# A change to a kernel

A Trainium2 kernel in raw Bass. Each change is traced through the code before it is run; then its result is given, and at the end why.

## The inputs

From the reference program:

~~~python
D_MODEL = 1024
BATCH = 1
SEQ = 512
DEPTH = 1
HEAD_DIM = 64
D_ATTN = D_MODEL // 2
D_RWKV = D_MODEL - D_ATTN
D_MIX = D_ATTN + D_RWKV
N_ATTN_HEADS = D_ATTN // HEAD_DIM
N_RWKV_HEADS = D_RWKV // HEAD_DIM
DILATED_BRANCHES = ((128, 1), (512, 4), (2048, 16))
Q_BLOCK = 128
LORA_DECAY = 32
LORA_AAA = 32
LORA_MV = 32
LORA_GATE = 96
D_FF = 4 * D_MODEL
NORM_EPS = 1e-6
GN_EPS = 64e-5
N_SHIFT = 3 * D_RWKV + LORA_DECAY + LORA_AAA + LORA_GATE
N_COLS_FIRST = 3 * D_ATTN + N_SHIFT
N_COLS_REST = N_COLS_FIRST + LORA_MV
N_ATTN_HEADS_2 = 8
ATTN_WIDTH = N_ATTN_HEADS_2 * HEAD_DIM
POOL_WIDTH = D_MODEL - ATTN_WIDTH
POOL_WINDOWS = (2, 4, 8, 16)
N_POOL_GROUPS = len(POOL_WINDOWS)
POOL_GROUP = POOL_WIDTH // N_POOL_GROUPS
IN_WIDTH = 3 * ATTN_WIDTH + POOL_WIDTH
MOBA_BLOCK = 256
MOBA_TOPK = 3
QUERY_CHUNK = 32
D_FF_2 = 4 * D_MODEL
EPS = 1e-6
_drawn_inputs = setup_inputs
def setup_inputs(seed=0):
    out = dict(first_inputs(seed))
    for name, value in second_inputs(seed + 1).items():
        if name != "x":
            out[name + "_2"] = value
    return out
def setup_inputs(seed=0):
    import zlib
    import numpy as np
    out = dict(_drawn_inputs(seed))
    spreads = {}
    factors = {'decay_up': 4.921,
     'aaa_a0': 3.62,
     'gn_w': 3.133,
     'gn_b': 8.0,
     'norm_mix_2': 7.107,
     'pool_scale_2': 21.851,
     'norm_mlp_2': 19.055,
     'norm_final_2': 7.401}
    for name, (base, spread) in spreads.items():
        noise = np.random.default_rng([zlib.crc32(name.encode()), seed]).standard_normal(out[name].shape)
        drawn = base * np.exp(spread * noise) if base else spread * noise
        out[name] = __import__('jax').numpy.asarray(drawn.astype(out[name].dtype))
    for name, factor in factors.items():
        out[name] = (out[name] * factor).astype(out[name].dtype)
    return out
~~~

## The kernel

This version passes the check below. Parts that the changes do not touch are left out, as marked.

~~~python
from contextlib import ExitStack
import numpy as np
import concourse.bass as bass
from concourse import mybir
F32 = mybir.dt.float32
F32R = mybir.dt.float32r
I32 = mybir.dt.int32
ALU = mybir.AluOpType
ACT = mybir.ActivationFunctionType
AX = mybir.AxisListType.X
P = 128
S = 512
# ... lines 13 to 15 left out
H = 8
N = 64
HP = H // 2
# ... lines 19 to 22 left out
CH = 64
# ... lines 24 to 35 left out
    at = 0
# ... lines 37 to 44 left out
def program(nc, a, out):
    with ExitStack() as ctx:
# ... lines 47 to 54 left out
        with ExitStack() as s:
            r = held(s)
            Z1 = r("Z1", [P, 2, 2, S])
            first_KA = r("first_KA", [P, 2, HP, 2, CH])
# ... lines 59 to 62 left out
            r("w_raw_rest", [P, KT * GW - 4 * HP * CH - 10 * H])
# ... lines 64 to 91 left out
        with ExitStack() as s:
            r = held(s)
            LA, KA, KG, Vb, Rm = [], [], [], [], []
            for n in range(2):
                LA.append(r(f"LA{n}", [P, 2, HP, 2, CH]))
                KA.append(r(f"KA{n}", [P, 2, HP, 2, CH]))
            for n in range(2):
                KG.append(r(f"KG{n}", [P, H, 2 * N]))
                Vb.append(r(f"Vb{n}", [P, H, N]))
                Rm.append(r(f"Rm{n}", [P, H, CH]))
# ... lines 102 to 116 left out
        with ExitStack() as s:
            r = held(s)
            qkT = r("qkT", [P, 2 * HP, S])
            Vn = r("Vn", [P, TT, 512])
            krkv = r("krkv", [P, 4 * HP, S])
            bh = r("bh", [P, HP, S])
            dC = r("dC", [P, HP, S // CH])
            lmask = r("lmask", [P, 1 + len(LEVELS), CH])
            tri = r("tri", [P, 2, CH])
            identc = r("identc", [P, CH])
            with ExitStack() as s3:
                r3 = held(s3)
                zraw = r3("zraw", [P, 2, S + 1])
                lora_up = r3("lora_up", [P, 3, 512])
                xwa = r3("xwa", [P, S])
                xag = r3("xag", [P, S])
                starts = r3("starts", [P, S])
# ... lines 134 to 140 stand in the diff
                btb = r3("btb", [P, HP, P])
                ktn = r3("ktn", [P, H, N])
                btn = r3("btn", [P, H, N])
                ysq = r3("ysq", [P, H, N])
                var = r3("var", [P, H])
                yrs = r3("yrs", [P, H])
        with ExitStack() as s:
            r = held(s)
            r("below_masks", [P, 2 * HP * S])
            big_mask = r("big_mask", [P, 1 + len(LEVELS), P])
            big_tri = r("big_tri", [P, 2, P])
        with ExitStack() as s:
            r = held(s)
            r("below_attention", [P, 2 * HP * S + TT * 512])
            bias = r("bias", [P, H, S])
            m_hi = r("m_hi", [P, HP, S], F32R)
            m_lo = r("m_lo", [P, HP, S], F32R)
# ... lines 158 to 191 left out
        WU = tmp[:, 0:2, :].rearrange("q a (h n) -> q (a h) n", n=2 * N)
        Mt = tmp[:, 2:4, :].rearrange("q s (h n) -> q s h n", n=CH)
        Tm, Qm = (hsq[:, n, :].rearrange("q (h n) -> q h n", n=CH) for n in range(2))
        yc = rstd[:, :].rearrange("q (h n) -> q h n", n=N)
        first_LA = hn_odd[:, :].rearrange("q (e p a t) -> q e p a t", e=2, p=HP, a=2)
        LA = [first_LA, LA[1], LA[0], LA[1]]
        KA = [first_KA, KA[1], KA[0], KA[1]]
        Rm = [rstd[:, :].rearrange("q (h t) -> q h t", t=CH), Rm[1], Rm[0], Rm[1]]
        ps = ctx.enter_context(nc.psum_tensor("ps", [P, 8, S], F32))
        kap, rkv = krkv[:, 0:HP, :], krkv[:, HP:4 * HP, :]
        rk, vy = rkv[:, 0:2 * HP, :], rkv[:, 2 * HP:3 * HP, :]
        kr = krkv[:, 0:2 * HP, :].rearrange("q (a p) t -> q p a t", a=2)
        names = (
            "consts_built", "eps_built", "row_loaded", "gain_spread", "page_loaded", "page_turned", "par_ready", "lora_loaded", "wpool_loaded",
            "gain_loaded", "part_squared", "pre_ready", "sd_ready", "x_rows_ready", "hn_ready", "rows_turned", "slot_free",
            "yg_ready", "hhi_ready", "third_hi", "third_lo",
            "hlo_ready", "w_hi_ready", "w_lo_ready", "mm_done", "tile_evacuated", "shifted", "squared", "square_f32",
            "lora_act", "lora_hi", "lora_lo", "lora_mm", "lora_evacuated", "kk_sq", "kk_ss", "kk_norm",
            "cum_ready", "lx_ready", "decays_ready", "kk_ready", "prep_pool",
# ... lines 211 to 217 stand in the diff
            "wb_hi", "wb_lo", "half_hi", "half_lo", "d_hi", "s_sum", "u_ready", "c_added", "a_ready", "t_sum", "t_pool", "t_hi", "t_lo",
            "last_added", "last_square", "last_inverse", "last_rows", "out_ready", "stored",
        )
        sm = {n: sem(n) for n in names}
        w_in = [sem("w_in_even"), sem("w_in_odd")]
        x_in = [sem(f"x_in{c}") for c in range(TT)]
        blk = ctx.enter_context(nc.Block())
        def at(value, i=None, per=0):
            return value if i is None else i * per + value
        def cols(name, i=0, n=1):
            base = PAGE[name][0]
            if isinstance(i, int):
                return par[:, base + i:base + i + n]
            return par[:, bass.ds(i + base, n)]
        def block(t, i):
            return t.rearrange("p h (b t) -> p h b t", t=P)[:, :, i, :]
        def four(x, n=4):
            return x.unsqueeze(1).broadcast_to([P, n, P])
# ... lines 236 to 279 left out
        def rows(c):
            return slice(c * P, (c + 1) * P)
        def cols_of(g):
            return slice(g * GW, (g + 1) * GW)
        def landed(g):
            twice = (G_IN2 + n for n, (kind, p) in enumerate(IN2) if kind == "qk")
            return 16 * (g // 2 + 1 + sum(t <= g and t % 2 == g % 2 for t in twice))
        def half_step(tick):
            for p, t in enumerate(PAIR_AT):
# ... lines 289 to 298 left out
        def _(sp):
            def load(g, src, i=None, per=0, n=GW):
                if not (i is None and g < 2):
                    sp.wait_ge(sm["w_lo_ready"], at(g - 1, i, per))
                sp.dma_start(w_raw[:, g % 2, :, 0:n], src.rearrange("(k p) n -> p k n", p=P))\
# ... lines 304 to 306 left out
            def load_gain(dst, src):
                sp.dma_start(dst, src.broadcast_to([P, D])).then_inc(sm["gain_loaded"], 16)
# ... lines 309 to 315 left out
            for name, (row, n) in PAGE.items():
                if name.startswith("mu"):
                    start = {"mu": 0, "mu_wa": 1536, "mu_ag": 1568}[name]
                    src = a["mu_shift"][0, start:start + n * P].rearrange("(k p) -> k p", p=P)
                elif name == "r_k":
                    src = a[name].rearrange("o h n -> (o h n)").rearrange("(k p) -> k p", p=P)
                else:
                    src = a[name][0].rearrange("(k p) -> k p", p=P)
                sp.dma_start(page[row:row + n, :], src).then_inc(sm["page_loaded"], 16)
# ... lines 325 to 327 left out
            for m, src, row in ((0, "decay_up", 0), (1, "aaa_up", 32), (2, "gate_up", 32)):
                lines = a[src].shape[1]
                sp.wait_ge(sm["consts_built"], 2)
                sp.dma_start(lora_up[row:row + lines, m, :], a[src][0]).then_inc(sm["lora_loaded"], 16)
# ... lines 332 to 355 left out
            sp.wait_ge(sm["wu_done"], NB)
# ... lines 357 to 373 left out
            for n, (kind, p) in enumerate(IN2):
# ... lines 375 to 377 left out
                else:
                    sp.wait_ge(sm["w_lo_ready"], g - 1)
                    for k in range(2):
                        columns = slice(k * 512 + p * P, k * 512 + (p + 1) * P)
                        sp.dma_start(w_raw[:, g % 2, :, k * P:(k + 1) * P], w2[:, columns].rearrange("(k q) n -> q k n", q=P))\
                            .then_inc(w_in[g % 2], 16)
            for n in range(4):
                g, half, columns = G_OUT2 + n, (n + 1) % 2, slice(n // 2 * 512, n // 2 * 512 + 512)
# ... lines 386 to 400 left out
        def _(pe):
# ... lines 402 to 431 left out
            def product_natural(g, tile, then):
                for c in range(2):
                    pe.wait_ge(sm["w_lo_ready"], g + c + 1)
                    for b in range(2):
                        t = tile + 2 * c + b
                        pe.wait_ge(sm["tile_evacuated"], t - 3)
                        for q in range(2):
                            o = ps[:, t % 4, q * GW:(q + 1) * GW]
                            tok = slice((2 * b + q) * P, (2 * b + q + 1) * P)
# ... lines 441 to 447 left out
            def row_product(o, tok, g, hb, hi, lo, first, last, own=True, ks=range(KT)):
                for k in ks:
                    whi, wlo = w_hi[:, g % 2, k, :], w_lo[:, g % 2, k, :]
                    mm(o, hi[:, hb + k, tok], whi, start=first and own and k == ks[0], stop=False, skip_group_check=True)
                    mm(o, hi[:, hb + k, tok], wlo, start=False, stop=False, skip_group_check=True)
                    m = mm(o, lo[:, hb + k, tok], whi, start=False, stop=last and k == ks[-1], skip_group_check=True)
# ... lines 454 to 487 left out
            def half_tokens(n, o, w, half):
                for k in range(KT):
                    if k % 4 == 0:
                        pe.wait_ge(sm["hlo_ready"], H_NORM[n] + 4 * half + 3 + k // 4)
                    tok = slice(2 * half * P, 2 * (half + 1) * P)
# ... lines 493 to 515 left out
            def seven_products(b, q, u):
                g, tile, n = group(b, q, u), tile_at(b, q, u), seventh(b, q, u)
                low, high = slice(0, 2 * P), slice(2 * P, 4 * P)
                rhs = ((h_hi[:, 0:KH, low], h_lo[:, 0:KH, low]), (h_hi[:, KH:KT, low], h_lo[:, KH:KT, low]),
                       (th[:, 1, :, :], tl[:, 1, :, :]), (th[:, 0, :, :], tl[:, 0, :, :]), (th[:, 2, :, :], tl[:, 2, :, :]),
                       (h_hi[:, KH:KT, high], h_lo[:, KH:KT, high]), (th[:, 3, :, :], tl[:, 3, :, :]))
                def one(x, r, begin):
                    hi, lo = rhs[x]
                    o = region(b, q, u, r)
                    for k in range(KH):
                        whi, wlo = blocks(block_hi, u, x)[:, k, :], blocks(block_lo, u, x)[:, k, :]
                        mm(o, whi, hi[:, k, :], start=begin and k == 0, stop=False, skip_group_check=True)
                        mm(o, whi, lo[:, k, :], start=False, stop=False, skip_group_check=True)
                        m = mm(o, wlo, hi[:, k, :], start=False, stop=k == KH - 1, skip_group_check=True)
# ... lines 530 to 611 left out
            def lora(p):
# ... lines 613 to 616 left out
                c = slice(p * P, (p + 1) * P)
                lows = (slice(0, 32), slice(32, 64), slice(0, P))
                for some in ((0, 1), (2,)):
                    for n, (w, x) in enumerate(((up_hi, xl_hi), (up_hi, xl_lo), (up_lo, xl_hi))):
# ... lines 621 to 625 left out
                mm(ps[:, 7, :], ones64[:, :], hsq[:, 0, :], start=True, stop=True).then_inc(sm["kk_ss"], 1)
            def bonus_sum(p):
                pe.wait_ge(sm["bonus_in"], p + 1)
                mm(ps[:, 6, :], ones64[:, :], tmp[:, 1, :], start=True, stop=True).then_inc(sm["bonus_sum"], 1)
            def after_tile(g, j):
                n = 2 * (g - G_RKV) + j
                if 2 <= n <= HP + 1:
                    lora(n - 2)
                if g in PREP_IN:
                    (norm_sum, bonus_sum)[j](PREP_IN.index(g))
            for n in range(10):
                g, tile = G_RKV + n, T_RKV + 2 * n
                product(g, tile, [(tile + j) % 4 for j in range(2)], 0, h_hi, h_lo, between=lambda: after_tile(g, 0))
                after_tile(g, 1)
            def after(name, count):
                if count > 0:
                    pe.wait_ge(sm[name], count)
# ... lines 643 to 650 stand in the diff
                for p in range(HP):
                    for e, c in ((0, 0), (1, 1), (0, 1), (1, 0)):
                        m = mm(ps[half[c], bank(i) + e, p * P:(p + 1) * P], src[half[e], p, tok(i, c)], kr[half[e], p, :, tok(i, c)],
                               start=True, stop=True)
                        if p == HP - 1 and c != e:
                            m.then_inc(sm[done], 1)
            def turn_values(i):
                for p in range(HP):
                    m = mm(ps[:, bank(i), p * P:(p + 1) * P].rearrange("q (e n) -> q e n", e=2), vy[:, p, i * P:(i + 1) * P],
                           centre[:, :].rearrange("q (e n) -> q e n", e=2), start=True, stop=True)
                m.then_inc(sm["v_turned"], 1)
                for p in range(HP):
                    m = nc.tensor.transpose(ps[:, bank(i) + 1, p * P:(p + 1) * P], kap[:, p, i * P:(i + 1) * P], ident[:, :])
                m.then_inc(sm["kap_turned"], 1)
            def turn_keys(i):
                pe.wait_ge(sm["scaled"], 2 * i + 2)
                for p in range(HP):
                    m = nc.tensor.transpose(ps[:, 2, p * P:(p + 1) * P], ktb[:, p, :], ident[:, :])
                m.then_inc(sm["kt_turned"], 1)
                for p in range(HP):
                    m = nc.tensor.transpose(ps[:, 3, p * P:(p + 1) * P], btb[:, p, :], ident[:, :])
                m.then_inc(sm["bt_turned"], 1)
            def key_values(i):
                pe.wait_ge(sm["ka_masked"], 2 * i + 2)
                pe.wait_ge(sm["v_ready"], i + 1)
                pe.wait_ge(sm["kap_ready"], i + 1)
                after("kt_ready", i)
                after("bt_ready", i)
                for pair in (same_first[0:2], same_first[2:4]):
                    for p in range(HP):
                        for c, e in pair:
                            m = mm(ps[half[c], 2 + e, p * N:(p + 1) * N], KA[i][half[c], e, p, 0, :],
                                   Vb[i % 2][half[c], e * HP + p, :], start=True, stop=True)
                m.then_inc(sm["gv_done"], 1)
            nl = len(LEVELS)
# ... lines 686 to 692 stand in the diff
                pe.wait_ge(sm["t_ready"], n + 1)
                for pair in tiles(l):
                    for p in range(HP):
                        for c, e in pair:
                            h = e * HP + p
                            m = mm(ps[half[other(l, c, e)], e, p * CH:(p + 1) * CH], Mt[half[c], n % 2, h, :], Tm[half[c], h, :],
                                   start=True, stop=True)
                m.then_inc(sm["q_done"], 1)
            def update(i, l):
                n = nl * i + l
                pe.wait_ge(sm["q_ready"], n + 1)
                if l == 0:
                    pe.wait_ge(sm["r0_ready"], i + 1)
                else:
                    pe.wait_ge(sm["r_turned"], (nl - 1) * i + l)
                for pair in tiles(l):
                    for p in range(HP):
                        for c, e in pair:
                            h, x = e * HP + p, half[other(l, c, e)]
                            q, rm = Qm[x, h, :], Rm[i][x, h, :]
                            o = ps[half[c], e, 256 + p * CH:256 + (p + 1) * CH]
                            if l < nl - 1:
                                m = mm(o, rm, q, start=True, stop=True)
                            else:
                                m = mm(o, q, rm, start=True, stop=True)
                m.then_inc(sm["dt_done"], 1)
# ... lines 719 to 740 stand in the diff
                               start=True, stop=True)
                m.then_inc(sm["yt_done"], 1)
            def grow(i, b):
                if b == 2:
                    pe.wait_ge(sm["yt_ready"], i + 1)
                for p in range(HP):
                    for c, e in ((0, 0), (1, 1), (0, 1), (1, 0)):
                        h = e * HP + p
                        mm(ps[half[e], b + c, p * N:(p + 1) * N], ktn[half[c], h, :], Vb[i % 2][half[c], h, :],
                           start=p == 0, stop=False, skip_group_check=True)
# ... lines 751 to 776 stand in the diff
                if i + 1 < NB:
                    local_outputs(i, b)
# ... lines 779 to 785 stand in the diff
                pe.wait_ge(sm["yn_ready"], i + 1)
                for p in range(HP):
                    m = nc.tensor.transpose(ps[:, b, p * P:(p + 1) * P], yc[:, 2 * p:2 * p + 2, :].rearrange("q e n -> q (e n)"),
                                            ident[:, :])
                m.then_inc(sm["yn_turned"], 1)
            def scores(n):
                p, t = n // TT, n % TT
                after("max_ready", 2 * n)
                for e in range(2):
                    mm(ps[:, 4 + e, 0:(t + 1) * P], qkT[half[e], p, t * P:(t + 1) * P], qkT[half[e], HP + p, 0:(t + 1) * P],
                       start=True, stop=True).then_inc(sm["s_done"], 1)
            def turn_weights(m):
                n, e = m // 2, m % 2
                pe.wait_ge(sm["p_ready"], m + 1)
                after("pt_ready", m)
                for j in range(n % TT + 1):
                    k = nc.tensor.transpose(ps[:, 6, j * P:(j + 1) * P], Z1[:, n % 2, e, j * P:(j + 1) * P], ident[:, :])
                k.then_inc(sm["p_turned"], 1)
# ... lines 804 to 844 left out
            def beside(i, n):
# ... lines 846 to 864 left out
                if n == 7 and i + 1 < NB:
                    after("yc_ready", i)
# ... lines 867 to 888 left out
            for i in range(NB):
# ... lines 890 to 902 left out
                else:
                    pe.wait_ge(sm["yc_ready"], i)
# ... lines 905 to 1047 left out
        def _(act):
            af = nc.scalar.activation
            def split(g, i=None, per=0, n=GW):
# ... lines 1051 to 1053 left out
                af(w_hi[:, g % 2, :, 0:n], w_raw[:, g % 2, :, 0:n], ACT.Copy).then_inc(sm["w_hi_ready"], 1)
            def evacuate(g, j, tile, dst, i=None, per=0, func=ACT.Copy, scale=1.0, bank=None):
                act.wait_ge(sm["mm_done"], at(done(g) + j + 1, i, 2 * per))
                af(dst, ps[:, tile % 4 if bank is None else bank, :], func, scale=scale).then_inc(sm["tile_evacuated"], 1)
            def part(src, c, g):
                act.drain()
                af(hn[c % 2][:, 0:src.shape[-1]], src, ACT.Square, accum_out=ssq[:, c, g:g + 1]).then_inc(sm["part_squared"], 1)
# ... lines 1061 to 1071 left out
            def upper(n, c):
                for b in range(2):
                    act.wait_ge(sm["rows_turned"], 8 * n + 2 * c + b + 1)
                    af(h_hi[:, 4 * b:4 * b + 4, rows(c)], by_k(ps[:, 4 + 2 * (c % 2) + b, :]), ACT.Copy).then_inc(sm["hhi_ready"], 1)
            roots = [0]
            def split_half(g, j, first="half_hi"):
                columns = slice(j * P, (j + 1) * P)
                af(w_hi[:, g % 2, :, columns], w_raw[:, g % 2, :, columns], ACT.Copy)\
# ... lines 1080 to 1108 left out
            def block_upper(b, q, u, n, src, count=1):
                act.wait_ge(sm["mm_done"], block_free(b, q, u, n + count - 1))
                return af(blocks(block_hi, u, n, count), src, ACT.Copy)
# ... lines 1112 to 1115 left out
            def upper_sum(b, q, u, n):
                act.wait_ge(sm["s_sum"], 4 * seventh(b, q, u) + {SUM1: 1, SUM2: 2, SUM3: 3, SUM4: 4}[n])
                src = {SUM1: S1, SUM2: S2, SUM3: raw(group(b, q, u), 2), SUM4: S4}[n]
                block_upper(b, q, u, n, src).then_inc(sm["w_hi_ready" if n == SUM3 else "wb_hi"], 1)
# ... lines 1120 to 1123 left out
            def copied(b, q, u, step):
# ... lines 1125 to 1127 left out
                af(half_slot(b, q, u, j, n), region(b, q, u, 0), ACT.Copy).then_inc(sm["u_ready"], 1)
# ... lines 1129 to 1144 left out
            def upper_t(b, n):
                src, count = ((tf1[:, 1], 3), (tf1[:, 0], 2), (tf2[:, 0], 1), (tf2[:, 1], 2))[n]
# ... lines 1147 to 1150 left out
                af(th[:, (1, 0, 2, 3)[n]], src, ACT.Copy).then_inc(sm["t_hi"], 1)
            def down_upper(g, half):
                act.wait_ge(w_in[g % 2], landed(g))
                act.wait_ge(sm["mm_done"], done(g - 1) + 2 * half + 2)
                k = slice(KH * half, KH * (half + 1))
                m = af(w_hi[:, g % 2, k, :], w_raw[:, g % 2, k, :], ACT.Copy)
# ... lines 1157 to 1194 left out
            def ffn(b):
# ... lines 1196 to 1214 left out
                for q in range(4):
# ... lines 1216 to 1225 left out
                    for c in range(4 if q < 3 else 2):
# ... lines 1227 to 1232 left out
                        for j in range(2):
# ... lines 1234 to 1237 left out
                            elif q == 0 and b == 0:
                                act.wait_ge(sm["mm_done"], done(g + c) + j + 1)
                                af(yw[:, 2 * j:2 * j + 2, cols_of(c)], two(ps[:, (tile + 2 * c + j) % 4, :]), ACT.Copy)\
# ... lines 1241 to 1263 left out
            af(par[:, 0:PAGE_ROWS], ps[:, 3, 0:PAGE_ROWS], ACT.Copy).then_inc(sm["par_ready"], 1)
            for j in range(2):
                act.wait_ge(sm["mm_done"], j + 1)
                act.wait_ge(sm["consts_built"], 2)
                af(zraw[:, j, 1:S + 1], ps[:, j, :], ACT.Copy).then_inc(sm["tile_evacuated"], 1)
            act.wait_ge(sm["lora_loaded"], 48)
            af(up_hi[:, :, :], lora_up[:, :, :], ACT.Copy).then_inc(sm["lora_hi"], 1)
# ... lines 1271 to 1275 left out
            af(xl_hi[:, 0, :], xwa[:, :], ACT.Copy).then_inc(sm["lora_hi"], 1)
            af(xl_hi[:, 1, :], xag[:, :], ACT.Copy).then_inc(sm["lora_hi"], 1)
            def lora(p):
# ... lines 1279 to 1281 left out
                af(gT[:, p, :], ps[:, 6, :], ACT.Copy).then_inc(sm["lora_evacuated"], 1)
            def norm_square(p):
# ... lines 1284 to 1286 left out
                af(tmp[:, 0, :], rk[:, HP + p, :], ACT.Copy, scale=cols("k_k", p))
# ... lines 1288 to 1323 left out
            act.wait_ge(sm["prep_pool"], HP + 1)
            def pair(b, w):
                return ps[:, b:b + 2, 0:w]
            def turned_values(i):
                act.wait_ge(sm["v_turned"], i + 1)
                af(Vb[i % 2][:, :, :].rearrange("q (e p) n -> q p e n", e=2),
                   ps[:, 2 if i else 6, :].rearrange("q (p e n) -> q p e n", e=2, n=N), ACT.Copy).then_inc(sm["v_ready"], 1)
                act.wait_ge(sm["kap_turned"], i + 1)
                af(KG[i % 2][:, :, 0:N].rearrange("q (e p) n -> q p e n", e=2),
                   ps[:, 3 if i else 7, :].rearrange("q (p e n) -> q p e n", e=2, n=N), ACT.Copy).then_inc(sm["kap_ready"], 1)
            def turned_keys(i):
                act.wait_ge(sm["kt_turned"], i + 1)
                af(ktn[:, :, :].rearrange("q (e p) n -> q p e n", e=2),
                   ps[:, 2, :].rearrange("q (p e n) -> q p e n", e=2, n=N), ACT.Copy).then_inc(sm["kt_ready"], 1)
                act.wait_ge(sm["bt_turned"], i + 1)
                af(btn[:, :, :].rearrange("q (e p) n -> q p e n", e=2),
                   ps[:, 3, :].rearrange("q (p e n) -> q p e n", e=2, n=N), ACT.Copy).then_inc(sm["bt_ready"], 1)
            def key_values(i):
# ... lines 1342 to 1364 stand in the diff
                af(ysq[:, :, :], yc[:, :, :], ACT.Square, scale=N ** -0.5).then_inc(sm["ysq_ready"], 1)
            def weights(m):
                n, e = m // 2, m % 2
                w = (n % TT + 1) * P
                at_ = m // 8 * 8 + e * TT + n % TT
                act.wait_ge(sm["max_ready"], m + 1)
                af(Z1[:, n % 2, e, 0:w], Z1[:, n % 2, e, 0:w], ACT.Exp, bias=negmax1[:, m:m + 1], scale=-1.0,
                   accum_out=rowsum1[:, at_:at_ + 1]).then_inc(sm["p_ready"], 1)
            def turned_weights(m):
                w = (m // 2 % TT + 1) * P
                act.wait_ge(sm["p_turned"], m + 1)
                if m > 1:
                    act.wait_ge(sm["pv_done"], m - 1)
                af(PT1[:, m % 2, 0:w], ps[:, 6, 0:w], ACT.Copy).then_inc(sm["pt_ready"], 1)
            def mix_squares(t):
                act.wait_ge(sm["o1_ready"], HP)
                act.wait_ge(sm["pv_done"], 4 * H)
                for c in range(t, t + 2):
# ... lines 1383 to 1386 left out
            def upper_mix(c):
                af(h_hi[:, c, :], qkT[:, c, :], ACT.Copy).then_inc(sm["hhi_ready"], 1)
            def turned_mix(c):
                act.wait_ge(sm["o_turned"], c + 1)
                af(qkT[:, c, :], ps[:, 4 + c % 2, :], ACT.Copy, scale=cols("attn_out_gain", c)).then_inc(sm["mix_f32"], 1)
# ... lines 1392 to 1419 left out
            def natural_v(g, tile):
                for c in range(2):
                    split(g + c + 1)
                    for b in range(2):
# ... lines 1424 to 1427 left out
                        af(Vn[:, 2 * b:2 * b + 2, c * GW:(c + 1) * GW],
                           ps[:, (tile + 2 * c + b) % 4, :].rearrange("p (t n) -> p t n", t=2), ACT.Copy)\
# ... lines 1430 to 1432 left out
            for i in range(NB):
                for l in range(nl):
# ... lines 1435 to 1438 left out
                    dst, ready = (Tm, "t_ready") if l < nl - 1 else (Rm[i], "r_final")
                    af(dst[:, :, :].rearrange("q (e p) t -> q e (p t)", e=2), ps[:, 0:2, 256:512], ACT.Copy).then_inc(sm[ready], 1)
# ... lines 1441 to 1445 left out
            def upper_output(p, columns, blocks):
                act.wait_ge(sm["y_ready"], blocks)
                af(y_hi[:, p, columns], vy[:, p, columns], ACT.Copy).then_inc(sm["hhi_ready"], 1)
# ... lines 1449 to 1451 left out
            upper_output(slice(0, HP), slice(0, 2 * P), 2)
            upper_output(slice(0, HP), rows(2), 3)
# ... lines 1454 to 1464 left out
            def turned_weights2(m):
# ... lines 1466 to 1468 left out
                af(PT2[:, m % 2, 0:w], ps[:, 6, 0:w], ACT.Copy).then_inc(sm["pt_ready"], 1)
            def tick(n):
# ... lines 1471 to 1476 left out
                if n in (12, 20):
                    p = (n - 12) // 8
                    act.wait_ge(sm["pv_done"], 4 * H + TT * (p + 1))
                    af(qkT[:, p, :], ps[:, 7, :], ACT.Copy).then_inc(sm["mix_f32"], 1)
                if n in (33, 34):
                    act.wait_ge(sm["mm_done"], done(G_OUT2))
                    af(h_hi[:, n - 33, :], qkT[:, n - 33, :], ACT.Copy).then_inc(sm["hhi_ready"], 1)
                if n in (36, 44):
                    p = 2 + (n - 36) // 8
                    act.wait_ge(sm["pv_done"], 4 * H + TT * (p + 1))
                    af(h_hi[:, p, :], ps[:, 7, :], ACT.Copy).then_inc(sm["hhi_ready"], 1)
            def mixed(n, j):
# ... lines 1489 to 1492 left out
                else:
                    act.wait_ge(sm["mm_done"], done(g) + j + 1)
                    af(Vn[:, 2 * j:2 * j + 2, p * GW:(p + 1) * GW], two(ps[:, (tile + j) % 4, :]), ACT.Copy)\
                        .then_inc(sm["tile_evacuated"], 1)
            def in_and_attention():
# ... lines 1498 to 1502 left out
                def upper_pooled(g):
                    act.wait_ge(sm["pooled"], g + 1)
                    af(m_hi[:, g, :], ps[:, 6 + g % 2, :], ACT.Copy, scale=cols("pool_scale_2", g)).then_inc(sm["hhi_ready"], 1)
# ... lines 1506 to 1524 left out
            for p in range(2):
                upper_output(slice(2 * p, 2 * p + 2), rows(3), NB)
# ... lines 1527 to 1572 left out
            af(xn[:, TT - 1, 0:S], xn[:, TT - 1, 0:S], ACT.Copy, scale=sd[:, TT - 1:TT]).then_inc(sm["last_rows"], 1)
        @blk.vector
        def _(dve):
# ... lines 1576 to 1580 left out
            def lower(h, k, src):
                dve.wait_ge(sm["hhi_ready"], h + k + 1)
                v.tensor_tensor(h_lo[:, k, :], src, h_hi[:, k, :].bitcast(F32), ALU.subtract).then_inc(sm["hlo_ready"], 1)
# ... lines 1584 to 1587 left out
            def scaled_rows(c, at_, dst, gain=gpre):
                return v.scalar_tensor_tensor(out=dst, in0=xn[:, c, :], scalar=sd[:, at_:at_ + 1], in1=gain,
# ... lines 1590 to 1605 left out
            def lower_rest(g):
                dve.wait_ge(sm["w_hi_ready"], g + 1)
                dve.wait_ge(sm["w_lo_ready"], g)
                columns = slice(P, 2 * P)
# ... lines 1610 to 1657 left out
            def block_lower(u, n, src, count=1):
                return v.tensor_tensor(blocks(block_lo, u, n, count), src, blocks(block_hi, u, n, count).bitcast(F32), ALU.subtract)
            def lower_block(b, q, u, n):
                g = group(b, q, u)
                src = {A11: w_raw[:, g % 2, :, 0:P], SUM1: S1, SUM2: S2, SUM3: raw(g, 2), SUM4: S4, A22: raw(g, 3)}[n]
                if n == SUM3:
                    dve.wait_ge(sm["w_hi_ready"], g + 1)
                    block_lower(u, n, src).then_inc(sm["w_lo_ready"], 1)
                else:
                    dve.wait_ge(sm["wb_hi"], block_at(b, q, u, n))
                    block_lower(u, n, src, 2 if n == A11 else 1).then_inc(sm["wb_lo"], 1)
            def down_lower(b, q, half):
# ... lines 1670 to 1674 left out
                k = slice(KH * half, KH * (half + 1))
# ... lines 1676 to 1693 left out
            def sums_t():
                def banks(k):
                    return [(slice(c * P, (c + 1) * P), by_k(ps[:, 4 + 2 * c + k, :])) for c in range(2)]
# ... lines 1697 to 1708 left out
            def lower_t(b, n):
                src, at_ = ((tf1[:, 1], 1), (tf1[:, 0], 0), (tf2[:, 0], 2), (tf2[:, 1], 3))[n]
                dve.wait_ge(sm["t_hi"], 4 * b + n + 1)
                v.tensor_tensor(tl[:, at_], src, th[:, at_].bitcast(F32), ALU.subtract).then_inc(sm["t_lo"], 1)
# ... lines 1713 to 1743 left out
            def add_rows(dst, tile, g, j, columns):
                dve.wait_ge(sm["mm_done"], done(g) + j + 1)
                o = dst[:, 2 * j:2 * j + 2, columns]
# ... lines 1747 to 1827 left out
            def shift(slot, dst, mu):
                v.tensor_tensor(hn_odd[:, slot * S:(slot + 1) * S], zraw[:, slot, 0:S], zraw[:, slot, 1:S + 1], ALU.subtract)
                dve.drain()
                v.scalar_tensor_tensor(out=dst, in0=hn_odd[:, slot * S:(slot + 1) * S], scalar=mu, in1=zraw[:, slot, 1:S + 1],
# ... lines 1832 to 1845 left out
            def prep_decayed(p):
                dve.wait_ge(sm["decays_ready"], p + 1)
                v.tensor_tensor(rk[:, HP + p, :], rk[:, HP + p, :], eI, ALU.mult)
                v.tensor_copy(dC[:, p, :], eD[:, CH - 1:S:CH])
# ... lines 1850 to 1866 left out
            for j, (dst, mu) in enumerate(((xwa, "mu_wa"), (xag, "mu_ag"))):
                dve.wait_ge(sm["tile_evacuated"], j + 1)
                shift(j, dst[:, :], cols(mu))
            dve.nop().then_inc(sm["prep_done"], 1)
            def lower_lora(n, dst, src, hi):
                dve.wait_ge(sm["lora_hi"], n)
                v.tensor_tensor(dst, src, hi.bitcast(F32), ALU.subtract).then_inc(sm["lora_lo"], 1)
# ... lines 1874 to 1899 left out
            def masked(i, dst, done, ready):
                for e in range(2):
                    dve.wait_ge(sm[done], 2 * i + 2)
                    v.tensor_tensor(dst[i][:, e, :, :, :].rearrange("q p a t -> q p (a t)"),
# ... lines 1904 to 1906 left out
            def first_inverse(i):
                dve.wait_ge(sm["r0_ready"], i + 1)
                v.transpose(Tm[:, :, :].rearrange("q h t -> q (h t)"), Rm[i][:, :, :].rearrange("q h t -> q (h t)"))\
                    .then_inc(sm["t_ready"], 1)
            def received(i, b):
                dve.wait_ge(sm["yt_done"], i + 1)
                v.tensor_tensor(Yt[:, :, :, :].rearrange("q p c t -> q c p t"), ps[:, b:b + 2, 0:256].rearrange("q c (p t) -> q c p t", t=CH),
                                rk[:, 0:HP, i * P:(i + 1) * P].rearrange("q p (c t) -> q c p t", c=2), ALU.add)\
                    .then_inc(sm["yt_ready"], 1)
            def decay(i, c):
                n = 2 * i + c
                v.tensor_tensor(Sd[:, :, :], Sc[:, n % 3, :, :], dC[:, :, n:n + 1].broadcast_to([P, HP, N]), ALU.mult)
                dve.drain()
            def advanced(i, c, b):
                n = 2 * i + c
                dve.wait_ge(sm["x_done"], n + 1)
                v.tensor_tensor(Sc[:, (n + 1) % 3, :, :], Sd[:, :, :], ps[:, b + c, 0:256].rearrange("q (p n) -> q p n", n=N), ALU.add)\
                    .then_inc(sm["s_ready"], 1)
# ... lines 1925 to 1930 left out
            def normalised(i):
# ... lines 1932 to 1935 left out
                v.tensor_tensor(yc[:, :, :], yc[:, :, :], yrs[:, :].unsqueeze(2).broadcast_to([P, H, N]), ALU.mult)\
# ... lines 1937 to 1974 left out
            def beside(i, n):
# ... lines 1976 to 1987 left out
                if n == 7 and i + 1 < NB:
                    masked(i + 1, LA, "la_done", "la_masked")
                if n == 8 and i:
                    variance(i - 1)
                if n == 8 and i + 1 < NB:
                    masked(i + 1, KA, "ka_done", "ka_masked")
                if n == 9 and i + 1 < NB:
                    first_inverse(i + 1)
            v.memset(Sc[:, 0, :, :], 0.0).then_inc(sm["s_ready"], 1)
            masked(0, LA, "la_done", "la_masked")
# ... lines 1998 to 2000 left out
            masked(0, KA, "ka_done", "ka_masked")
            biased(0)
            biased(1)
            for i in range(NB):
                for l in range(nl):
                    n = nl * i + l
                    dve.wait_ge(sm["q_done"], n + 1)
                    v.tensor_tensor(Qm[:, :, :].rearrange("q (e p) t -> q e p t", e=2),
                                    identc[:, :].unsqueeze(1).unsqueeze(1).broadcast_to([P, 2, HP, CH]),
                                    ps[:, 0:2, 0:256].rearrange("q e (p t) -> q e p t", t=CH), ALU.subtract).then_inc(sm["q_ready"], 1)
# ... lines 2011 to 2014 left out
                    if l < nl - 1:
                        dve.wait_ge(sm["t_ready"], n + 2)
                        low, high, whole = slice(0, CH), slice(CH, P), slice(0, P)
                        for dst, src, e in ((whole, whole, 0), (low, high, 1), (high, low, 1)):
                            m = v.transpose(Rm[i][dst, e * HP:(e + 1) * HP, :].rearrange("q p t -> q (p t)"),
                                            Tm[src, e * HP:(e + 1) * HP, :].rearrange("q p t -> q (p t)"))
                        m.then_inc(sm["r_turned"], 1)
# ... lines 2022 to 2029 left out
            lower_output(1, slice(0, HP), slice(0, 2 * P))
            lower_output(2, slice(0, HP), rows(2))
# ... lines 2032 to 2044 left out
            for p in range(2):
                lower_output(3 + p, slice(2 * p, 2 * p + 2), rows(3))
# ... lines 2047 to 2066 left out
            def lower_mix(p, src):
                dve.wait_ge(sm["hhi_ready"], H_OUT2 + HP + p + 1)
                v.tensor_tensor(h_lo[:, p, :], src, h_hi[:, p, :].bitcast(F32), ALU.subtract).then_inc(sm["hlo_ready"], 1)
# ... lines 2070 to 2080 left out
            def window(g):
# ... lines 2082 to 2084 left out
                for s in range(g + 1):
                    src, dst = upad[:, s % 2, :], upad[:, (s + 1) % 2, :]
                    v.tensor_tensor(dst[:, 16:16 + S], src[:, 16:16 + S], src[:, 16 - 2 ** s:16 - 2 ** s + S], ALU.add)
# ... lines 2088 to 2114 left out
            def last_down1(c):
# ... lines 2116 to 2121 left out
                columns = slice(2 * GW, 4 * GW)
# ... lines 2123 to 2169 left out
            for c in range(2):
                dve.wait_ge(sm["mm_done"], done(g) + c + 1)
                last_sum(c, slice(2 * GW, 4 * GW)).then_inc(sm["tile_evacuated"], 1)
# ... lines 2173 to 2175 left out
            last_sum(c, slice(2 * GW, 3 * GW)).then_inc(sm["last_added"], 1)
            dve.wait_ge(sm["mm_done"], done(g) + 2 + 1)
            last_sum(2, slice(2 * GW, 4 * GW)).then_inc(sm["tile_evacuated"], 1)
# ... lines 2179 to 2184 left out
            last_sum(c, slice(3 * GW, 4 * GW), 4).then_inc(sm["tile_evacuated"], 1)
# ... lines 2186 to 2192 left out
        def _(pool):
# ... lines 2194 to 2227 left out
            g_.memset(starts[:, 0:S:CH], 0.0).then_inc(sm["consts_built"], 1)
# ... lines 2229 to 2233 left out
            for m in range(2):
                block_diagonal(big_tri[:, m, :], CH)
# ... lines 2236 to 2244 left out
            pool.drain()
            for c in range(2):
                q = slice(c * CH, (c + 1) * CH)
                g_.tensor_copy(lmask[q, :, :], big_mask[q, :, q])
                g_.tensor_copy(tri[q, :, :], big_tri[q, :, q])
                g_.tensor_copy(identc[q, :], ident[q, q])
            pool.drain()
            pool.nop().then_inc(sm["prep_pool"], 1)
            for p in range(HP):
                pool.wait_ge(sm["cum_ready"], p + 1)
                g_.tensor_tensor(lx, tmp[:, 3, :], kap[:, p, :], ALU.subtract).then_inc(sm["lx_ready"], 1)
                pool.wait_ge(sm["decays_ready"], p + 1)
                pool.wait_ge(sm["bonus_in"], p + 1)
                g_.tensor_tensor(rk[:, p, :], rk[:, p, :], eD, ALU.mult)
                g_.tensor_tensor(bh[:, p, :], bh[:, p, :], eI, ALU.mult)
                pool.drain()
                pool.wait_ge(sm["kk_ready"], p + 1)
# ... lines 2262 to 2268 stand in the diff
                    pool.wait_ge(sm["bt_turned"], i)
                for dst, src in ((ktb, rk[:, HP:2 * HP, :]), (btb, bh)):
                    g_.tensor_tensor(dst[:, :, :].rearrange("q p (c t) -> q p c t", t=CH),
                                     src[:, :, i * P:(i + 1) * P].rearrange("q p (c t) -> q p c t", t=CH),
                                     dC[:, :, 2 * i:2 * i + 2].unsqueeze(3).broadcast_to([P, HP, 2, CH]), ALU.mult)\
                        .then_inc(sm["scaled"], 1)
            def lower_part(i):
                return LA[i][:, :, :, 0, :].rearrange("q e p t -> q (e p) t")
            def spread(x):
                return x.unsqueeze(1).broadcast_to([P, H, CH])
            def first_inverse(i):
                pool.wait_ge(sm["la_masked"], 2 * i + 2)
                if i > 1:
                    pool.wait_ge(sm["wu_done"], i - 1)
                g_.tensor_tensor(Rm[i][:, :, :], lower_part(i), spread(lmask[:, 0, :]), ALU.mult)
                pool.drain()
                g_.tensor_tensor(Rm[i][:, :, :], spread(identc[:, :]), Rm[i][:, :, :], ALU.subtract).then_inc(sm["r0_ready"], 1)
# ... lines 2286 to 2375 left out
            def other_half(n, g):
                pool.wait_ge(sm["w_hi_ready"], g + 1)
                pool.wait_ge(sm["half_lo"], 2 * n - 1)
                columns = slice(P, 2 * P)
# ... lines 2380 to 2417 left out
        array = np.ascontiguousarray(inputs[name])
# ... lines 2419 to 2423 left out
~~~

## The check

Each version is built for the chip and then run in the instruction-level simulator with its race detector on. The run must end, and the outputs must be finite and agree with the reference within bounds. A version can fail by a data race, a semaphore race, a deadlock, NaN or inf, wrong values, a read of memory that it has not written, or a refusal by the build. The simulator fills memory that was never written with NaN and refuses most reads of bytes that still belong to an earlier tile.

## Change 1, to the kernel above

~~~diff
--- before.py
+++ after.py
@@ -134,7 +134,7 @@
             with ExitStack() as s3:
                 r3 = held(s3)
                 Yt = r3("Yt", [P, HP, 2, CH])
-                Fb = r3("Fb", [P, 2, HP, P])
+                Fb = r3("Fb", [P, 2, HP, N])
                 Sc = r3("Sc", [P, 3, HP, N])
                 Sd = r3("Sd", [P, HP, N])
                 ktb = r3("ktb", [P, HP, P])
@@ -211,7 +211,7 @@
             "bonus_in", "bonus_sum", "prep_done", "gates_folded", "scaled", "la_done", "la_masked", "ka_done", "ka_masked",
             "v_turned", "v_ready", "kap_turned", "kap_ready", "kt_turned", "kt_ready", "bt_turned", "bt_ready",
             "gv_done", "gv_ready", "r0_ready", "t_ready", "m_ready", "q_done", "q_ready", "dt_done",
-            "r_turned", "r_final", "wu_done", "wu_ready", "f_done", "f_ready", "yt_done", "yt_ready", "x_done", "s_ready",
+            "r_turned", "r_final", "wu_done", "wu_ready", "f_done", "f_ready", "yt_done", "yt_ready", "grown", "x_done", "s_ready",
             "y_local", "y_done", "yc_ready", "ysq_ready", "var_ready", "yrs_ready", "yn_ready", "yn_turned", "y_scaled", "y_ready",
             "bias_built", "p_scaled", "s_done", "max_ready", "p_ready", "p_turned", "pt_ready",
             "pv_done", "o1_ready", "o_sd", "o_scaled", "o_turned", "mix_f32", "window_ready", "pooled",
@@ -643,8 +643,8 @@
             def tok(i, c):
                 return slice(i * P + c * CH, i * P + (c + 1) * CH)
             half = (slice(0, CH), slice(CH, P))
+            all_tiles = ((0, 0), (1, 0), (0, 1), (1, 1))
             same_first = ((0, 0), (1, 1), (1, 0), (0, 1))
-            crossed_first = ((1, 0), (0, 1), (0, 0), (1, 1))
             def bank(i):
                 return 2 if i else 6
             def gram(i, src, done):
@@ -686,7 +686,7 @@
             def other(l, c, e):
                 return c ^ e if l else c
             def tiles(l):
-                return (((0, 0), (1, 0), (0, 1), (1, 1)),) if l else (same_first[0:2], same_first[2:4])
+                return (all_tiles,) if l else (same_first[0:2], same_first[2:4])
             def double(i, l):
                 n = nl * i + l
                 pe.wait_ge(sm["m_ready"], n + 1)
@@ -719,22 +719,21 @@
             def solve(i, b):
                 pe.wait_ge(sm["r_final"], i + 1)
                 pe.wait_ge(sm["gv_ready"], i + 1)
-                for pair in (same_first[0:2], same_first[2:4]):
-                    for p in range(HP):
-                        for c, e in pair:
-                            h = e * HP + p
-                            m = mm(ps[half[c], b + e, p * P:(p + 1) * P], Rm[i][half[c], h, :], KG[i % 2][half[c], h, :],
-                                   start=True, stop=True)
+                for p in range(HP):
+                    for c, e in all_tiles:
+                        h = e * HP + p
+                        m = mm(ps[half[c ^ e], b + e, p * P:(p + 1) * P], Rm[i][half[c], h, :], KG[i % 2][half[c], h, :],
+                               start=True, stop=True)
                 m.then_inc(sm["wu_done"], 1)
             def carry(i, b):
-                pe.wait_ge(sm["wu_ready"], 2 * i + 2)
+                pe.wait_ge(sm["wu_ready"], 3 * i + 3)
                 for p in range(HP):
                     for c, e in ((0, 0), (1, 1), (0, 1), (1, 0)):
                         h = e * HP + p
                         m = mm(ps[half[e], b + c, p * N:(p + 1) * N], WU[half[c], h, 0:N], btn[half[c], h, :], start=True, stop=True)
                 m.then_inc(sm["f_done"], 1)
             def receive(i, b):
-                pe.wait_ge(sm["f_ready"], 2 * i + 2)
+                pe.wait_ge(sm["f_ready"], i + 1)
                 for p in range(HP):
                     for c, e in ((0, 0), (1, 1), (0, 1), (1, 0)):
                         m = mm(ps[half[e], b + c, p * CH:(p + 1) * CH], WU[half[c], e * HP + p, 0:N], LA[i][half[c], e, p, 1, :],
@@ -751,26 +750,27 @@
                 for p in range(HP):
                     for c, e in ((0, 0), (1, 1), (0, 1), (1, 0)):
                         h = e * HP + p
-                        mm(ps[half[e], b + c, p * N:(p + 1) * N], btn[half[c], h, :], WU[half[c], h, N:2 * N],
-                           start=False, stop=False, skip_group_check=True)
+                        m = mm(ps[half[e], b + c, p * N:(p + 1) * N], btn[half[c], h, :], WU[half[c], h, N:2 * N],
+                               start=False, stop=False, skip_group_check=True)
+                m.then_inc(sm["grown"], 1)
             def advance(i, c, b):
                 pe.wait_ge(sm["s_ready"], 2 * i + c + 1)
+                pe.wait_ge(sm["grown"], i + 1)
                 for p in range(HP):
-                    m = mm(ps[:, b + c, p * N:(p + 1) * N], Fb[:, c, p, :], Sc[:, (2 * i + c) % 3, p, :],
-                           start=False, stop=p == HP - 1, skip_group_check=True)
+                    for e in range(2):
+                        m = mm(ps[half[e], b + c, p * N:(p + 1) * N], Fb[half[e], c, p, :], Sc[half[e], (2 * i + c) % 3, p, :],
+                               start=False, stop=p == HP - 1, skip_group_check=True)
                 m.then_inc(sm["x_done"], 1)
             def local_outputs(i, b):
                 pe.wait_ge(sm["yt_ready"], i + 1)
-                for n, pair in enumerate((crossed_first[0:2], crossed_first[2:4])):
-                    for p in range(HP):
-                        for c, e in pair:
-                            mm(ps[half[c], b + e, p * N:(p + 1) * N], KA[i][half[c], e, p, 1, :], Vb[i % 2][half[c], e * HP + p, :],
-                               start=p == 0, stop=False, skip_group_check=True)
-                for pair in (crossed_first[0:2], crossed_first[2:4]):
-                    for p in range(HP):
-                        for c, e in pair:
-                            m = mm(ps[half[c], b + e, p * N:(p + 1) * N], LA[i][half[c], e, p, 1, :], WU[half[c], e * HP + p, N:2 * N],
-                                   start=False, stop=False, skip_group_check=True)
+                for p in range(HP):
+                    for c, e in all_tiles:
+                        mm(ps[half[c ^ e], b + e, p * N:(p + 1) * N], KA[i][half[c], e, p, 1, :], Vb[i % 2][half[c], e * HP + p, :],
+                           start=p == 0, stop=False, skip_group_check=True)
+                for p in range(HP):
+                    for c, e in all_tiles:
+                        m = mm(ps[half[c ^ e], b + e, p * N:(p + 1) * N], LA[i][half[c], e, p, 1, :], WU[half[c], e * HP + p, N:2 * N],
+                               start=False, stop=False, skip_group_check=True)
                 m.then_inc(sm["y_local"], 1)
             def outputs(i, b):
                 pe.wait_ge(sm["s_ready"], 2 * i + 3)
@@ -779,7 +779,7 @@
                 pe.wait_ge(sm["y_local"], i + 1)
                 for p in range(HP):
                     for e, c in ((0, 0), (1, 1), (0, 1), (1, 0)):
-                        m = mm(ps[half[c], b + e, p * N:(p + 1) * N], Yt[half[e], p, c, :], Sc[half[e], (2 * i + c) % 3, p, :],
+                        m = mm(ps[half[c ^ e], b + e, p * N:(p + 1) * N], Yt[half[e], p, c, :], Sc[half[e], (2 * i + c) % 3, p, :],
                                start=False, stop=p == HP - 1, skip_group_check=True)
                 m.then_inc(sm["y_done"], 1)
             def turn_output(i, b):
@@ -1342,23 +1342,23 @@
                 act.wait_ge(sm["gv_done"], i + 1)
                 af(KG[i % 2][:, :, N:2 * N].rearrange("q (e p) n -> q e p n", e=2),
                    pair(2, 256).rearrange("q e (p n) -> q e p n", n=N), ACT.Copy).then_inc(sm["gv_ready"], 1)
+            low, high = slice(0, CH), slice(CH, P)
+            placed = ((slice(0, P), slice(0, P), 0), (low, high, 1), (high, low, 1))
             def solved(i, b):
                 act.wait_ge(sm["wu_done"], i + 1)
-                for e in range(2):
-                    af(WU[:, e * HP:(e + 1) * HP, :], ps[:, b + e, :].rearrange("q (p n) -> q p n", n=2 * N), ACT.Copy,
+                for dst, src, e in placed:
+                    af(WU[dst, e * HP:(e + 1) * HP, :], ps[src, b + e, :].rearrange("q (p n) -> q p n", n=2 * N), ACT.Copy,
                        scale=-1.0).then_inc(sm["wu_ready"], 1)
             def carried(i, b):
                 act.wait_ge(sm["f_done"], i + 1)
-                for e in range(2):
-                    q = slice(64 * e, 64 * e + 64)
-                    af(Fb[q, :, :, q], ps[q, b:b + 2, 0:256].rearrange("q c (p n) -> q c p n", n=N), ACT.Copy)\
-                        .then_inc(sm["f_ready"], 1)
+                af(Fb[:, :, :, :], ps[:, b:b + 2, 0:256].rearrange("q c (p n) -> q c p n", n=N), ACT.Copy).then_inc(sm["f_ready"], 1)
             def output(i, b):
                 act.wait_ge(sm["y_done"], i + 1)
                 if i:
                     act.wait_ge(sm["yn_turned"], i)
-                af(yc[:, :, :].rearrange("q (p e) n -> q e p n", e=2), pair(b, 256).rearrange("q e (p n) -> q e p n", n=N),
-                   ACT.Copy).then_inc(sm["yc_ready"], 1)
+                for dst, src, e in placed:
+                    m = af(yc[dst, e::2, :], ps[src, b + e, 0:256].rearrange("q (p n) -> q p n", n=N), ACT.Copy)
+                m.then_inc(sm["yc_ready"], 1)
                 act.drain()
                 if i:
                     act.wait_ge(sm["y_ready"], i)
@@ -2262,7 +2262,6 @@
                 g_.tensor_tensor(bh[:, p, :], bh[:, p, :], tmp[:, 2, :], ALU.mult).then_inc(sm["prep_pool"], 1)
             pool.wait_ge(sm["prep_done"], HP + 1)
             pool.wait_ge(sm["prep_pool"], HP + 1)
-            g_.memset(Fb[:, :, :, :], 0.0)
             nl = len(LEVELS)
             def scale_block(i):
                 if i:
~~~

### Trace

1. The diff, in order:
   - `Fb` shrinks from `[P, 2, HP, P]` to `[P, 2, HP, N]`, so `Sc` to `yrs` move down.
   - The semaphore `grown` is added.
   - `all_tiles` replaces `crossed_first`; `tiles(l)` keeps its values.
   - `solve` writes `half[c ^ e]` of bank b+e.
   - `carry` waits for 3i+3 and `receive` for i+1.
   - `grow` increments `grown`. `advance` waits on it and splits into two 64-row products.
   - `local_outputs` and `outputs` write `half[c ^ e]`.
   - `solved` makes three copies through `placed`, `carried` one, `output` three.
   - Pool's memset of `Fb` goes.

2. Layout. Does the move put a tensor over live bytes? Old tenants of the same space, in bytes: `zraw` 0-4104, `lora_up` to 10248, `xwa` to 12296, `xag` to 14344, `starts` to 16392. New tenants: `Yt` 0-2048, `Fb` to 4096, `Sc` to 7168, `Sd` to 8192, `ktb` to 10240, `btb` to 12288, `ktn` to 14336, `btn` to 16384, `ysq` to 18432. Padding moves these by a few bytes only.
   - `Sc[:, 0]` (4096-5120) now covers the last 8 bytes of `zraw` and part of `lora_up`. `v.memset(Sc[:, 0, :, :], 0.0)` is a DVE instruction. The printed reader of `zraw`, `shift`, is on DVE and earlier; between it and the memset a wait or an explicit drain is needed. ACT's printed reading of `lora_up` ends with `lora_hi`, on which `lower_lora` waits.
   - `ktb` and `btb` cover `lora_up` and `xwa`. Pool writes them after `pool.wait_ge(sm["prep_done"], HP + 1)`, when DVE's preparation is complete.
   - `ktn` and `btn` cover `xag` and `starts`. ACT writes them after `kt_turned` and `bt_turned`, which follow `scaled`, which follows that same wait.
   The space used falls, so the move fits.

3. The removed memset. Who fills `Fb` before it is read? Before, the off-diagonal blocks needed zeros. Now `carried` writes all 2·4·64 columns on 128 partitions from `ps[:, b:b+2, 0:256]`. `carry` fills bank b+c, `half[e]`, columns p·64, for all four (c, e) and four p, so every byte copied is written. `advance` reads `Fb[half[e], c, p, :]`, the block for head (e, p). No zeros are needed. Nothing waited on the memset through a semaphore of its own, and the two waits above it remain.
   `Fb` (2048-4096) overlays `zraw`. ACT writes it after `f_done`, far down the chain from `prep_done`.

4. `solve`, p=0. (0,0): rows 0-63 to partitions 0-63, bank b. (1,0): rows 64-127 to partitions 64-127, bank b. (0,1): rows 0-63 to partitions 64-127, bank b+1. (1,1): rows 64-127 to partitions 0-63, bank b+1. Could two row tiles meet in one bank and quadrant? The Trainium skill's PSUM page says that raises a collision. For each (bank, output half) exactly one c exists, for p=0, 1, 2 and 3 alike. All four outputs are distinct regions, each with start=True and 128 columns, 512 columns in total.

5. `solved`. For e=1, chunk 0 lies at partitions 64-127. `placed` has `(low, high, 1)`, so destination 0-63 reads source 64-127, and `(high, low, 1)` the reverse. `WU` is again in natural order, as `carry`, `receive`, `grow` and `local_outputs` need with `WU[half[c], h, ...]`. The scale -1.0 is kept. ACT may read PSUM and write SBUF, with a start partition for each operand at 0 or 64, as the DVE transposes do with `low` and `high`. Shapes are [64, 4, 128] on both sides.

6. Counts. `wu_ready` gains 3 per block: 3, 6, 9, 12, and `carry` waits for 3, 6, 9, 12. `f_ready` gains 1 per block, and `receive` waits for 1 to 4. A stale printed wait on either would be wrong, but none shows. The incrementer is ACT alone, in FIFO order.

7. `grow` and `advance`. In `grow`, bank b+c is written by row tile c on both output halves. In `advance`, row tile e writes `half[e]` of bank b+c. For c=0, e=1, row tile 1 follows row tile 0 on bank b, partitions 64-127. Is that ordered? `pe.wait_ge(sm["grown"], i + 1)` stands in between, with the increment on the last product of `grow`; the skill's TensorE page states that matmuls complete in program order. The printed code calls the increment once per `grow`, so block 0 gives 1 and block 3 gives 4. Within `advance`, e=0 and e=1 use separate halves.
   The values match: `Fb[half[e]].T @ Sc[half[e]]` is what the block diagonal gave. start=False adds on bits set by `grow`; each (c, e) region starts at p=0, clears its own two quadrants once, and later p overwrite clear columns.

8. `Fb` and `Sc` rewriting. `carried(i+1)` waits for `f_done` i+2. Those products follow block i's `advance` on PE if the unprinted call order is as for the old `Fb`, whose lifetime was the same. `Sc` rotates by three, unchanged.

9. `local_outputs`, p=0. The same map as `solve`: each bank and half belongs to one c, in both loops, so start at p=0 clears only its own quadrants. The second loop uses the same row tile on the same region. Then `outputs`: row tile e, bank b+e, `half[c ^ e]`. Here (e=0, c=1) writes bank b, partitions 64-127, which row tile 1 wrote. `pe.wait_ge(sm["y_local"], i + 1)` precedes it. Chunk c of head (e, p) lands on `half[c ^ e]` in all three sums, so the terms meet in the right rows.

10. `output`. The three copies restore the order with `yc[dst, e::2, :]`, heads 2p+e, which is the old `(p e)`. Together they cover 128 partitions × 8 heads. Only the last increments `yc_ready`; ScalarE is strict FIFO, so it covers the first two. The wait on `yn_turned` stands before all three, and `act.drain()` before `ysq`.

11. Names. `low`, `high` and `placed` are set before the functions that use them; `crossed_first` has no printed user left. One more semaphore joins the list, below the 256 on the core, of which some are reserved.

12. Weighing. No fault appears. The riskiest new access is the 64-row `advance` on a bank quadrant that the other row tile has just written, closed by the wait on `grown`. Next comes the crossed output of heads with e=1, undone by `placed` in both readers. What remains is unprinted calls or waits on `wu_ready`. The forecast is that the version passes.

Verdict before the run: it passes the check (chance of passing: 89 in 100).

### Result

The version passed the check. It also gave the right result on a Trainium2 chip.

## Why change 1 passed

A near version failed with a data race:

~~~text
PsumBankConflict: PSUM bank conflict (core 0): PE WRITE(ps) and the earlier PE WRITE(ps) both use PSUM bank 2, partitions 64-95, and nothing orders them: the earlier instruction is PE instruction #1383 and engine PE is only synchronized with PE instructions through #1330. PSUM collision: two Tensor Engine matmuls from different row tiles (stationary operands at SBUF partitions 0 and 64, tiling mode 64x64) write the same PSUM bank quadrant (partitions 64-127 and 64-127) without ordering. The PE array runs different row tiles of one tiling mode concurrently; on trn2 this is NRT error 1004 (PSUM_COLLISION) at 4 or more fp32 columns per matmul and silently wrong sums at 1-2 columns.
[cut]
~~~

From that version to this one:

~~~diff
--- before.py
+++ after.py
@@ -212,5 +212,5 @@
             "v_turned", "v_ready", "kap_turned", "kap_ready", "kt_turned", "kt_ready", "bt_turned", "bt_ready",
             "gv_done", "gv_ready", "r0_ready", "t_ready", "m_ready", "q_done", "q_ready", "dt_done",
-            "r_turned", "r_final", "wu_done", "wu_ready", "f_done", "f_ready", "yt_done", "yt_ready", "x_done", "s_ready",
+            "r_turned", "r_final", "wu_done", "wu_ready", "f_done", "f_ready", "yt_done", "yt_ready", "grown", "x_done", "s_ready",
             "y_local", "y_done", "yc_ready", "ysq_ready", "var_ready", "yrs_ready", "yn_ready", "yn_turned", "y_scaled", "y_ready",
             "bias_built", "p_scaled", "s_done", "max_ready", "p_ready", "p_turned", "pt_ready",
@@ -751,8 +751,10 @@
                     for c, e in ((0, 0), (1, 1), (0, 1), (1, 0)):
                         h = e * HP + p
-                        mm(ps[half[e], b + c, p * N:(p + 1) * N], btn[half[c], h, :], WU[half[c], h, N:2 * N],
-                           start=False, stop=False, skip_group_check=True)
+                        m = mm(ps[half[e], b + c, p * N:(p + 1) * N], btn[half[c], h, :], WU[half[c], h, N:2 * N],
+                               start=False, stop=False, skip_group_check=True)
+                m.then_inc(sm["grown"], 1)
             def advance(i, c, b):
                 pe.wait_ge(sm["s_ready"], 2 * i + c + 1)
+                pe.wait_ge(sm["grown"], i + 1)
                 for p in range(HP):
                     for e in range(2):
~~~

The riskiest place is `advance`. It used to be one 128-row product; now it is two 64-row products with `Fb[half[e], c, p, :]` stationary, writing `ps[half[e], b + c, ...]`. In `grow`, the stationary operand `btn[half[c], h, :]` writes the same bank and output half. Where c differs from e, two different row tiles therefore meet in one bank quadrant.

The deciding rule is in the Trainium skill's PSUM page and in the message, which agree: different row tiles of one tiling mode must not write one bank quadrant unordered. Queue order alone is not enough.

The line that keeps it right is `pe.wait_ge(sm["grown"], i + 1)`, fed by `m.then_inc(sm["grown"], 1)` on the last product of `grow`.

The near version lacks exactly these lines. Its message reports bank 2, row tiles at SBUF partitions 0 and 64, both writing partitions 64-127, and PE synchronized with itself only through #1330 while the earlier write is #1383. The message names no function, but the lines that differ only order `grow` before `advance`. Partitions 64-127 mean e=1, and differing row tiles then mean c=0, so the pair is `grow` with c=0, e=1 against `advance` with c=0, e=1. The near version on a chip: not run.

The crossed outputs hold for two reasons. `half[c ^ e]` gives each bank and half a single c, and `placed` restores the order on reading. In `outputs` the row tile does change, and `pe.wait_ge(sm["y_local"], i + 1)` orders that.

The trace in hindsight. The forecast was right. Step 7 decided it: it found row tile 1 following row tile 0 on bank b, partitions 64-127, and closed it with the wait on `grown`. The near version's message confirms that risk.

The byte offsets, the `wu_ready` counts 3 to 12 and the `f_ready` counts 1 to 4 recount correctly.

Step 8 rested on the unprinted call order, and steps 6, 7 and 11 partly on left-out callers and users. The pass settles in the simulator the doubts about stale `wu_ready` waits, `Fb` reuse and the moved buffers; the chip run gave the right result.

To carry over. When a full-height product that accumulates into PSUM is split into 64-row products, compare the stationary operand's row tile with that of every earlier write to the same bank quadrant. Where they differ in one tiling mode, look for an explicit drain or a wait that covers the last earlier product.
